# A change to a kernel

A Trainium2 kernel in Tile. Each change is traced through the code before it is run; then its result is given, and at the end why.

## The reference

~~~python
import numpy as np
def setup_inputs():
    return {
        "x": np.random.randn(8192, 8192).astype(np.float32),
    }
def reference(x: np.ndarray) -> np.ndarray:
    a, b = np.split(x, 2, axis=-1)
    return a * (1 / (1 + np.exp(-b)))
import numpy as _np_drawn
_drawn = setup_inputs
def setup_inputs():
    _np_drawn.random.seed(32211537)
    return _drawn()
~~~

## The kernel

This version passes the check below.

~~~python
from contextlib import ExitStack
import concourse.bass as bass
import concourse.tile as tile
from concourse import mybir
from concourse._compat import with_exitstack
P = 128
R = 2
SLOTS = 2
QUARTERS = [slice(k * 1024, (k + 1) * 1024) for k in range(4)]
HALVES = [slice(0, 2048), slice(2048, 4096)]
class _Program:
    def __init__(self, nc, x, out):
        self.nc = nc
        fp32 = mybir.dt.float32
        n_rows, n_cols = x.shape
        self.half = n_cols // 2
        self.n_tiles = n_rows // (P * R) + 1
        bounds = [0, *range(P, n_rows, P * R), n_rows]
        self.r = [(b - a) // P for a, b in zip(bounds, bounds[1:])]
        per = lambda t: [t[a:b].rearrange("(p r) m -> p (r m)", p=P) for a, b in zip(bounds, bounds[1:])]
        self.x, self.out = per(x), per(out)
        self.xs = [nc.alloc_sbuf_tensor(f"x_sb{s}", [P, R * n_cols], fp32).ap() for s in range(SLOTS)]
        self.os = [nc.alloc_sbuf_tensor(f"o_sb{s}", [P, R * self.half], fp32).ap() for s in range(SLOTS)]
        self.loaded = [nc.alloc_semaphore(f"loaded{s}") for s in range(SLOTS)]
        self.ready = [nc.alloc_semaphore(f"ready{s}") for s in range(SLOTS)]
        self.product = nc.alloc_semaphore("product")
        self.sigmoid = nc.alloc_semaphore("sigmoid")
        self.arrived = nc.alloc_semaphore("arrived")
        self.last = nc.alloc_semaphore("last")
        self.to_ready, self.stored = [0] * SLOTS, [0] * SLOTS
        self.products = self.sigmoids = self.lasts = 0
        self.done = {}
    def load(self, i):
        s = i % SLOTS
        ins = self.nc.sync.dma_start(out=self.xs[s][:, : self.r[i] * 2 * self.half], in_=self.x[i])
        ins.then_inc(self.loaded[s], 16)
        if i >= SLOTS:
            ins._wait_ge(self.product, self.done[i - SLOTS])
        return ins
    def work(self, i, pieces):
        nc, s = self.nc, i % SLOTS
        rows = self.xs[s].rearrange("p (r h m) -> p r h m", r=R, h=2)
        packed = self.os[s].rearrange("p (r m) -> p r m", r=R)
        waits = []
        for k, (r, c) in enumerate(pieces):
            b = rows[:, r, 1, c]
            sig = nc.scalar.activation(out=b, in_=b, func=mybir.ActivationFunctionType.Sigmoid)
            if k == 0:
                sig._wait_ge(self.loaded[s], 16 * (i // SLOTS + 1))
                self.to_ready[s] += 1 + self.stored[s]
                waits.append((self.ready[s], self.to_ready[s]))
                sig.then_inc(self.ready[s], 1)
                self.stored[s] = 0
            else:
                self.sigmoids += 1
                waits.append((self.sigmoid, self.sigmoids))
                sig.then_inc(self.sigmoid, 1)
        for (r, c), wait in zip(pieces, waits):
            mul = nc.vector.tensor_mul(out=packed[:, r, c], in0=rows[:, r, 0, c], in1=rows[:, r, 1, c])
            mul._wait_ge(*wait)
            mul.then_inc(self.product, 1)
            self.products += 1
        self.done[i] = self.products
    def store(self, i, lo=0, hi=None, products=None):
        s, final = i % SLOTS, i == self.n_tiles - 1
        hi = self.r[i] * self.half if hi is None else hi
        queue = self.nc.sync if final else self.nc.scalar
        ins = queue.dma_start(out=self.out[i][:, lo:hi], in_=self.os[s][:, lo:hi])
        ins._wait_ge(self.product, self.done[i] if products is None else products)
        if final:
            self.lasts += 16
            ins.then_inc(self.last, 16)
        else:
            self.stored[s] += 16
            ins.then_inc(self.ready[s], 16)
        return ins
    def trace(self):
        n, half = self.n_tiles, self.half
        one = slice(0, 1)
        whole = [(slice(0, R), slice(0, half))]
        fourths = [(slice(r, r + 1), c) for r in range(R) for c in HALVES]
        works = {0: [(one, c) for c in (QUARTERS[0], QUARTERS[1], HALVES[1])], 1: fourths,
                 n - 2: fourths, n - 1: [(one, c) for c in QUARTERS]}
        self.load(1)
        for i in range(n):
            self.work(i, works.get(i, whole))
            if i + SLOTS < n:
                self.load(i + SLOTS)
            self.store(i)
    def close(self):
        nc, s = self.nc, (self.n_tiles - 2) % SLOTS
        for engine in (nc.scalar, nc.vector, nc.sync):
            engine.drain().then_inc(self.arrived, 1)
        nc.gpsimd.wait_ge(self.arrived, 3)
        nc.gpsimd.wait_ge(self.ready[s], self.to_ready[s] + self.stored[s])
        ids = sorted(h.num for h in (*self.loaded, *self.ready, self.product, self.sigmoid, self.arrived))
        assert ids == list(range(ids[0], ids[-1] + 1)) and self.last.num not in ids
        nc.gpsimd.sem_clear(range(ids[0], ids[-1] + 1))
        nc.gpsimd.drain()
        nc.sync.wait_ge(self.last, self.lasts).then_inc(self.last, -self.lasts)
def _launch_early(nc):
    SP = mybir.EngineType.SP
    entry, body = (b.instructions for b in nc.main_func.blocks[:2])
    load = next(i for i in body if i.engine == SP and i.opcode == "DMACopy")
    assert not load.sync_info.on_wait
    body.remove(load)
    where = next(k for k, i in enumerate(entry) if i.engine == SP and i.opcode == "Drain")
    entry.insert(where, load)
@with_exitstack
def kernel_body(
    ctx: ExitStack,
    tc: tile.TileContext,
    x: bass.AP,
    out: bass.AP,
):
    nc = tc.nc
    prog = _Program(nc, x, out)
    tc.info.no_tile_sem_insts.add(prog.load(0).ins.name)
    tc.close()
    tc.compile()
    _launch_early(nc)
    prog.trace()
    prog.close()
_INS = ['x']
_OUTS = [((8192, 4096), 'float32')]
def kernel(**inputs):
    import numpy as _np
    import concourse.bacc as _bacc
    import concourse.tile as _tile
    from concourse import mybir as _mybir
    from concourse.bass_utils import run_bass_kernel_spmd as _run
    nc = _bacc.Bacc("TRN2", target_bir_lowering=False, num_devices=1)
    arrays, args = {}, []
    for name in _INS:
        a = _np.ascontiguousarray(inputs[name])
        if a.dtype.kind in "iu":
            a = a.astype(_np.int64)
        arrays[f"in_{name}_dram"] = a
        args.append(nc.dram_tensor(f"in_{name}_dram", a.shape, _mybir.dt.from_np(a.dtype), kind="ExternalInput").ap())
    for i, (shape, dtype) in enumerate(_OUTS):
        dt = _mybir.dt.from_np(_np.dtype(dtype))
        args.append(nc.dram_tensor(f"out_{i}_dram", shape, dt, kind="ExternalOutput").ap())
    with _tile.TileContext(nc) as tc:
        kernel_body(tc, *args)
    r = _run(nc, [arrays], core_ids=[0])
    got = tuple(r.results[0][f"out_{i}_dram"] for i in range(len(_OUTS)))
    return got[0]
~~~

## The check

Each version is built for the chip and then run in the instruction-level simulator with its race detector on. The run must end, and the outputs must be finite and agree with the reference within bounds. A version can fail by a data race, a semaphore race, a deadlock, NaN or inf, wrong values, a read of memory that it has not written, or a refusal by the build. The simulator fills memory that was never written with NaN and refuses most reads of bytes that still belong to an earlier tile. Tile gives a tile its slot at its first write; tiles of one tag take their slots in the order in which the code first writes them, while other ready work may be reordered; a deadlock over slots is found when the kernel is built. The race detector takes semaphore waits and drains, with what follows from them, as order. Queue order serves between TensorE's matmuls and transposes, except in the row-tile case below; on another engine it does not order a compute instruction's write after an earlier compute instruction's read, whatever the distance. It also counts as data races, when nothing orders them, two engines on one PSUM bank and 32-partition quadrant, reads included; two matmuls from different row tiles of one tiling mode into one bank and quadrant; and two Pool instructions in which different Q7 cores both read or both write the same 16 partitions, the cores being counted from each operand's start partition. A wait on an engine's compute instruction covers its earlier compute instructions. Most reads of SBUF or PSUM bytes last written under another tensor's name are refused, padding included.

## Change 1, to the kernel above

~~~diff
--- before.py
+++ after.py
@@ -5,99 +5,127 @@
 from concourse._compat import with_exitstack
 P = 128
 R = 2
-SLOTS = 2
+HALF = 4096
 QUARTERS = [slice(k * 1024, (k + 1) * 1024) for k in range(4)]
 HALVES = [slice(0, 2048), slice(2048, 4096)]
+GROUPS = 14
+A, B, C = range(3)
 class _Program:
     def __init__(self, nc, x, out):
         self.nc = nc
         fp32 = mybir.dt.float32
         n_rows, n_cols = x.shape
-        self.half = n_cols // 2
-        self.n_tiles = n_rows // (P * R) + 1
-        bounds = [0, *range(P, n_rows, P * R), n_rows]
-        self.r = [(b - a) // P for a, b in zip(bounds, bounds[1:])]
-        per = lambda t: [t[a:b].rearrange("(p r) m -> p (r m)", p=P) for a, b in zip(bounds, bounds[1:])]
-        self.x, self.out = per(x), per(out)
-        self.xs = [nc.alloc_sbuf_tensor(f"x_sb{s}", [P, R * n_cols], fp32).ap() for s in range(SLOTS)]
-        self.os = [nc.alloc_sbuf_tensor(f"o_sb{s}", [P, R * self.half], fp32).ap() for s in range(SLOTS)]
-        self.loaded = [nc.alloc_semaphore(f"loaded{s}") for s in range(SLOTS)]
-        self.ready = [nc.alloc_semaphore(f"ready{s}") for s in range(SLOTS)]
+        assert n_cols == 2 * HALF and n_rows == 2 * P + 4 * P * GROUPS + 6 * P
+        self.slots = [nc.alloc_sbuf_tensor(f"slot{s}", [P, R * n_cols], fp32).ap() for s in range(3)]
+        self.loaded = [nc.alloc_semaphore(f"loaded{s}") for s in range(3)]
+        self.stored = [nc.alloc_semaphore(f"stored{s}") for s in range(3)]
         self.product = nc.alloc_semaphore("product")
         self.sigmoid = nc.alloc_semaphore("sigmoid")
+        self.drained = nc.alloc_semaphore("drained")
         self.arrived = nc.alloc_semaphore("arrived")
         self.last = nc.alloc_semaphore("last")
-        self.to_ready, self.stored = [0] * SLOTS, [0] * SLOTS
-        self.products = self.sigmoids = self.lasts = 0
-        self.done = {}
-    def load(self, i):
-        s = i % SLOTS
-        ins = self.nc.sync.dma_start(out=self.xs[s][:, : self.r[i] * 2 * self.half], in_=self.x[i])
+        self.loads, self.stores = [0] * 3, [0] * 3
+        self.products = self.sigmoids = self.drains = 0
+        def rows(t, lo, r):
+            return t[lo : lo + r * P].rearrange("(p r) m -> p (r m)", p=P)
+        tail = P + 4 * P * GROUPS
+        cut = lambda t: (
+            rows(t, 0, 1),
+            [rows(t, P + 4 * P * g, 4) for g in range(GROUPS)],
+            [rows(t, tail + 2 * P * k, 2) for k in range(3)],
+            rows(t, n_rows - P, 1),
+        )
+        (self.x_first, self.x_groups, self.x_tiles, self.x_last) = cut(x)
+        (self.o_first, self.o_groups, self.o_tiles, self.o_last) = cut(out)
+    def load(self, s, x, at=0, wait=None):
+        n = x.shape[1]
+        ins = self.nc.sync.dma_start(out=self.slots[s][:, at : at + n], in_=x)
         ins.then_inc(self.loaded[s], 16)
-        if i >= SLOTS:
-            ins._wait_ge(self.product, self.done[i - SLOTS])
+        self.loads[s] += 16
+        if wait:
+            ins._wait_ge(*wait)
         return ins
-    def work(self, i, pieces):
-        nc, s = self.nc, i % SLOTS
-        rows = self.xs[s].rearrange("p (r h m) -> p r h m", r=R, h=2)
-        packed = self.os[s].rearrange("p (r m) -> p r m", r=R)
-        waits = []
+    def work(self, s, pieces, to=None, at=0, to_at=0, signal=None):
+        nc = self.nc
+        n_rows = (self.slots[s].shape[1] - at) // (2 * HALF)
+        rows = self.slots[s][:, at:].rearrange("p (r h m) -> p r h m", r=n_rows, h=2)
+        packed = self.slots[s if to is None else to][:, to_at : to_at + n_rows * HALF]
+        packed = packed.rearrange("p (r m) -> p r m", r=n_rows)
+        first = self.sigmoids
         for k, (r, c) in enumerate(pieces):
-            b = rows[:, r, 1, c]
-            sig = nc.scalar.activation(out=b, in_=b, func=mybir.ActivationFunctionType.Sigmoid)
+            gate = rows[:, r, 1, c]
+            sig = nc.scalar.activation(out=gate, in_=gate, func=mybir.ActivationFunctionType.Sigmoid)
             if k == 0:
-                sig._wait_ge(self.loaded[s], 16 * (i // SLOTS + 1))
-                self.to_ready[s] += 1 + self.stored[s]
-                waits.append((self.ready[s], self.to_ready[s]))
-                sig.then_inc(self.ready[s], 1)
-                self.stored[s] = 0
+                sig._wait_ge(self.loaded[s], self.loads[s])
+            sig.then_inc(self.sigmoid, 1)
+            self.sigmoids += 1
+        for k, (r, c) in enumerate(pieces):
+            mul = nc.vector.tensor_mul(out=packed[:, r, c], in0=rows[:, r, 0, c], in1=rows[:, r, 1, c])
+            mul._wait_ge(self.sigmoid, first + k + 1)
+            if signal is None:
+                mul.then_inc(self.product, 1)
+                self.products += 1
             else:
-                self.sigmoids += 1
-                waits.append((self.sigmoid, self.sigmoids))
-                sig.then_inc(self.sigmoid, 1)
-        for (r, c), wait in zip(pieces, waits):
-            mul = nc.vector.tensor_mul(out=packed[:, r, c], in0=rows[:, r, 0, c], in1=rows[:, r, 1, c])
-            mul._wait_ge(*wait)
-            mul.then_inc(self.product, 1)
-            self.products += 1
-        self.done[i] = self.products
-    def store(self, i, lo=0, hi=None, products=None):
-        s, final = i % SLOTS, i == self.n_tiles - 1
-        hi = self.r[i] * self.half if hi is None else hi
-        queue = self.nc.sync if final else self.nc.scalar
-        ins = queue.dma_start(out=self.out[i][:, lo:hi], in_=self.os[s][:, lo:hi])
-        ins._wait_ge(self.product, self.done[i] if products is None else products)
-        if final:
-            self.lasts += 16
+                mul.then_inc(self.loaded[signal], 1)
+                self.loads[signal] += 1
+    def store(self, queue, s, out, at=0, products=None, last=False, **options):
+        n = out.shape[1]
+        ins = queue.dma_start(out=out, in_=self.slots[s][:, at : at + n], **options)
+        ins._wait_ge(self.product, self.products if products is None else products)
+        if last:
             ins.then_inc(self.last, 16)
+        elif queue is self.nc.gpsimd:
+            ins.then_inc(self.stored[s], 16)
+            self.stores[s] += 16
         else:
-            self.stored[s] += 16
-            ins.then_inc(self.ready[s], 16)
-        return ins
+            ins.then_inc(self.drained, 16)
+            self.drains += 16
     def trace(self):
-        n, half = self.n_tiles, self.half
+        nc = self.nc
         one = slice(0, 1)
-        whole = [(slice(0, R), slice(0, half))]
-        fourths = [(slice(r, r + 1), c) for r in range(R) for c in HALVES]
-        works = {0: [(one, c) for c in (QUARTERS[0], QUARTERS[1], HALVES[1])], 1: fourths,
-                 n - 2: fourths, n - 1: [(one, c) for c in QUARTERS]}
-        self.load(1)
-        for i in range(n):
-            self.work(i, works.get(i, whole))
-            if i + SLOTS < n:
-                self.load(i + SLOTS)
-            self.store(i)
+        pair = [(slice(0, R), slice(0, HALF))]
+        halves = [(slice(0, R), c) for c in HALVES]
+        pairs = [(x[:, : 4 * HALF], x[:, 4 * HALF :]) for x in self.x_groups]
+        half = 2 * HALF
+        self.load(A, pairs[0][0])
+        self.load(B, pairs[0][1])
+        self.work(C, [(one, c) for c in (QUARTERS[0], QUARTERS[1], HALVES[1])])
+        self.store(nc.scalar, C, self.o_first)
+        home, other = A, C
+        pairs.append(self.x_tiles)
+        for g in range(GROUPS):
+            self.work(home, pair, signal=B)
+            self.load(other, pairs[g + 1][0], wait=(self.stored[other], self.stores[other]) if g else (self.drained, 16))
+            self.work(B, pair, to=home, to_at=half)
+            self.load(B, pairs[g + 1][1], wait=(self.product, self.products))
+            self.store(nc.gpsimd, home, self.o_groups[g], single_packet=True)
+            home, other = other, home
+        self.work(home, halves)
+        self.load(other, self.x_tiles[2], wait=(self.stored[other], self.stores[other]))
+        self.load(home, self.x_last, at=half, wait=(self.product, self.products))
+        self.store(nc.scalar, home, self.o_tiles[0])
+        self.work(B, halves)
+        self.store(nc.scalar, B, self.o_tiles[1])
+        self.work(other, halves)
+        self.store(nc.scalar, other, self.o_tiles[2])
+        self.work(home, [(one, c) for c in HALVES], at=half, to_at=half)
+        for k, c in enumerate(HALVES):
+            self.store(nc.sync, home, self.o_last[:, c], half + c.start, self.products - 1 + k, last=True)
     def close(self):
-        nc, s = self.nc, (self.n_tiles - 2) % SLOTS
+        nc = self.nc
         for engine in (nc.scalar, nc.vector, nc.sync):
             engine.drain().then_inc(self.arrived, 1)
         nc.gpsimd.wait_ge(self.arrived, 3)
-        nc.gpsimd.wait_ge(self.ready[s], self.to_ready[s] + self.stored[s])
-        ids = sorted(h.num for h in (*self.loaded, *self.ready, self.product, self.sigmoid, self.arrived))
+        for s in (A, C):
+            nc.gpsimd.wait_ge(self.stored[s], self.stores[s])
+        nc.gpsimd.wait_ge(self.drained, self.drains)
+        ids = sorted(
+            h.num for h in (*self.loaded, *self.stored, self.drained, self.product, self.sigmoid, self.arrived)
+        )
         assert ids == list(range(ids[0], ids[-1] + 1)) and self.last.num not in ids
         nc.gpsimd.sem_clear(range(ids[0], ids[-1] + 1))
         nc.gpsimd.drain()
-        nc.sync.wait_ge(self.last, self.lasts).then_inc(self.last, -self.lasts)
+        nc.sync.wait_ge(self.last, 32).then_inc(self.last, -32)
 def _launch_early(nc):
     SP = mybir.EngineType.SP
     entry, body = (b.instructions for b in nc.main_func.blocks[:2])
@@ -115,7 +143,7 @@
 ):
     nc = tc.nc
     prog = _Program(nc, x, out)
-    tc.info.no_tile_sem_insts.add(prog.load(0).ins.name)
+    tc.info.no_tile_sem_insts.add(prog.load(C, prog.x_first).ins.name)
     tc.close()
     tc.compile()
     _launch_early(nc)
~~~

### Trace

1. The diff, hunk by hunk.
- Constants: `SLOTS` goes; `HALF=4096`, `GROUPS=14`, slots A, B, C = 0, 1, 2.
- `__init__`: three tensors `slot0..2` of [128, 16384] fp32 replace `x_sb`/`o_sb`; semaphores `loaded[3]`, `stored[3]`, `drained`; rows are cut into first (r=1), 14 groups (r=4), 3 tiles (r=2), last (r=1).
- `load`: offset `at`, optional wait.
- `work`: products are written into a slot, by default the slot being read; `signal` sends the mul's increment to `loaded[B]`.
- `store`: queue is an argument; GpSimd stores raise `stored[s]`, others `drained` or `last`; `**options` carries `single_packet=True`.
- `trace`: new schedule. `close`: new waits, `last` 32. The early load goes to C.

2. Sizes. 256 + 7168 + 768 = 8192, so the assert holds. tail = 128 + 7168 = 7296; tiles end at 8064 = n_rows − P. SBUF per partition: 3 × 16384 × 4 = 196,608 bytes against about 212,992 usable, 16 KiB spare. Semaphore order is loaded, stored, product, sigmoid, drained, arrived, last, so the ids stay contiguous without `last`. Group x is [128, 32768], split at 16384 into rows 0–1 and 2–3; `o_groups` is [128, 16384], rows 0–1 at 0:8192 and 2–3 at 8192:16384. The layout matches.

3. First tile. `work(C, ...)` with n_rows 2: `rows[:,0,0,c]` = [0:4096] and `packed[:,0,c]` = [0:4096], exactly in place. Only loaded bytes 0:8192 are read. Sigmoids 1–3, products 1–3. The store waits `product>=3` and raises `drained` to 16. The g=0 load into C waits `(self.drained, 16)`, after the store, the muls and their sigmoids. Ordered.

4. `work(home, pair, signal=B)`: one mul with out r0 [0:4096], r1 [4096:8192]; in0 r0 [0:4096], r1 [8192:12288]; in1 r0 [4096:8192], r1 [12288:16384]. Does the r1 output destroy row 0's gate before use? In one ascending stream row 0's gate is consumed before row 1's results are written, and a simulator that reads operands first gets the same values. The Trainium skill, "VectorE: DVE Perf Modes", limits the overlap hazard to the two-port modes, which `tensor_tensor` lacks. One instruction does not race with itself.

5. `work(B, pair, to=home, to_at=half)` writes home [8192:16384], which the home mul read on the same engine. Queue order does not order that write. Chain for g=0: loads[B] = 16, the home mul adds 1, giving 17. B's sigmoid waits `loaded[B]>=17`, which needs the DMA's 16 and the mul's 1. The B mul waits `sigmoid>=5`. The write follows the read through that chain.

6. Can `loaded[B]>=17` be met by other increments? The next load to B waits `product>=4`, the B mul, which comes after this wait. For g=1: 33, then 34 from the home mul; the wait of 34 needs all. That home mul follows the g=0 B mul on VectorE, so its increment cannot arrive before the wait on 17 has passed. For g=13 the wait is 17 × 14 = 238. No ambiguity.

7. `stored`. At g=1 home is C, other is A, stores[A] = 16 from g=0's store; the load into A waits 16. At g=2 the load into C waits stores[C] = 16. The store of home waits `product`, raised by the B mul, which covers the earlier home mul. A's second store (g=2) follows its load, which waited for the first, so each value has one meaning. At g=13 home is C, other A with stores[A] = 112; it loads `x_tiles[0]` into A and `x_tiles[1]` into B. After the loop home = A, other = C.

8. `single_packet=True` on a GpSimd DMA: the Trainium skill does not say what this option allows, and the builder's lines are not printed. No verdict rests on it. SWDGE and HWDGE increments use separate semaphores here (`stored` against `drained`, `loaded`).

9. `self.work(home, halves)`, with `halves = [(slice(0, R), c) for c in HALVES]`, two pieces on slot A, in place. Sigmoids first:
- sig0 (c=0:2048) reads and writes [4096:6144] and [12288:14336], raising `sigmoid` to first+1.
- sig1 (c=2048:4096) reads and writes [6144:8192] and [14336:16384], first+2.
Muls:
- mul0 waits first+1, writes [0:2048] and packed r1 = [4096:6144]; reads [0:2048], [8192:10240], [4096:6144], [12288:14336].
- mul1 waits first+2, writes [2048:4096] and [6144:8192]; reads [2048:4096], [10240:12288], [6144:8192], [14336:16384].
Does mul0 touch sig1's bytes? [4096:6144] against [6144:8192]: disjoint. Does mul1 read what mul0 wrote, or write what mul0 read? All ranges are disjoint. Each of row 0's gates is consumed inside the mul that overwrites it.

10. Tail loads. `load(other, x_tiles[2])` into C waits stores[C] = 112, g=13's store. `load(home, x_last, at=half)` writes A [8192:16384] and waits `product>=19` (3 + 14 + 2), covering mul0 and mul1 and through them both sigmoids. The store of `o_tiles[0]` reads A [0:8192], disjoint from that load. loads[A]: the wait for `x_tiles[0]` is ordered before the `x_last` load via product 19, so two DMAs never share `loaded[A]` in flight.

11. `work(B, halves)`: loads[B] = 238 + 16 = 254, from the load that waited `product>=17`. In place on B, same geometry as step 9; store waits 21. `work(other, halves)` on C, store waits 23. These three stores raise `drained` to 64; only `close` waits on the total. The early wait on 16 precedes them, since they depend on work downstream of C's g=0 load.

12. Last tile: at=8192, n_rows = 1; a = [8192:12288], gate = [12288:16384], packed = [8192:12288]. Pieces are disjoint and in place. Products 24, 25; the stores wait `products - 1 + k` = 24 and 25, reading 8192+c.start for 2048 columns. `last` reaches 32, matching `close`.

13. Deadlock. ScalarE's g=0 order: C sigmoids, store (needs product 3 only), then group sigmoids. SP at trip g: load other needs the store of g−1, which needs the B mul of g−1; load B needs the B mul of g, whose inputs were loaded earlier on SP. In the tail, each ACT store waits on muls whose sigmoids precede it. No cycle.

14. `close`. The clear follows drains of ACT, DVE and SP, plus `stored` 112/112 and `drained` 64. Every load increment was consumed by a sigmoid wait before ACT's drain. GpSimd's own product waits precede the clear on its queue, and their stores are awaited.

15. Weighing. No unordered access, ambiguous wait or cycle turned up. The riskiest new access is the B mul writing home [8192:16384] over bytes the home mul read; `mul.then_inc(self.loaded[signal], 1)` with the sigmoid's wait on `loaded[B]` closes it. The unseen handling of `single_packet` remains a residual risk. The forecast is a pass.

Verdict before the run: it passes the check (chance of passing: 72 in 100).

### Result

The version failed with a semaphore race.

~~~text
SemaphoreRace: Pool (I-222) drains, which waits for semaphore $103  to reach 112, the software DGE's count for the DMAs it queued on it, but the semaphore is at 0 after being decremented or cleared by Pool (I-221) without a dma_reset: on hardware Pool is still waiting (dma_reset the semaphore before clearing it).
~~~

## Trying a fix

The message says that Pool's drain I-222 waits for semaphore $103 to reach 112, the count the software DGE holds for it, while I-221 has put it back to 0. The group stores now go out through `self.store(nc.gpsimd, ...)`, whose line `ins.then_inc(self.stored[s], 16)` is new; before, no store used that queue. Fourteen groups alternate between A and C, seven each: 7 × 16 = 112, so $103 is likely one of these two `stored` semaphores. `close` waits for both totals, then `sem_clear` zeroes them and `nc.gpsimd.drain()` follows. The wait proves the data landed, but the clear leaves the DGE's own count at 112. A repair can reset that count after the waits and before the clear, for both semaphores. Moving the drain earlier would leave the stale count behind.

~~~diff
--- before.py
+++ after.py
@@ -124,4 +124,5 @@
         )
         assert ids == list(range(ids[0], ids[-1] + 1)) and self.last.num not in ids
+        nc.gpsimd.dma_reset(range(ids[0], ids[-1] + 1))
         nc.gpsimd.sem_clear(range(ids[0], ids[-1] + 1))
         nc.gpsimd.drain()
~~~

The reset covers the same contiguous range as the clear, so both `stored` semaphores that count to 112 are included, and the drain then has no stale target. It stands behind the waits for `arrived`, `stored` and `drained`, so no counted DMA is in flight; `last` lies outside the range. The risks are the call's argument form, which no printed line shows, and a later fault hidden by this one. The message's own naming of `dma_reset` outweighs them. Chance of passing: 83 in 100.

The patched version passed the check.

The pass bears out the cause and the call's argument form, which no printed line had shown; the patched version was not run on a chip. The patch cures the fault: the count is reset after the waits for the stores and before the clear. It gives up no overlap and no part of the change. That an earlier drain "would leave the stale count behind" remains an inference, since no run tried it.

## Why change 1 failed

The deciding rule comes from the message: a Pool drain waits for a semaphore to reach the software DGE's count for the DMAs queued on it, and a clear without `dma_reset` leaves that wait unmet. The message states that on hardware Pool would still be waiting, which is a hang.

The clear and the drain also stand in the passing kernel. There every DMA was issued from `nc.sync` or `nc.scalar`, so Pool had queued nothing on the cleared semaphores.

The trace in hindsight. Step 14 stopped short. It checked what precedes the clear: "GpSimd's own product waits precede the clear on its queue, and their stores are awaited." It never visited the next instruction, `nc.gpsimd.drain()`, and left unasked what that drain waits for now that Pool issues DMAs.

The printed code showed the new combination. Step 8 noted that software-DGE increments go to `stored`, and step 2 placed `stored` inside the contiguous range that `sem_clear` zeroes. The message gave the exact rule after the trace was written, but this pattern, absent from the passing kernel, warranted an open question and a lower chance. Step 15 put the residual risk on `single_packet`, which the patched version leaves in place and which passed. The counts 112, 238, 254, 64 and products 17 to 25 recount correctly.

To carry over. When a change moves DMAs onto the GpSimd queue, check whether their completion semaphores are cleared or decremented, here by `sem_clear`, before a `nc.gpsimd.drain()`; by the message, such semaphores need `dma_reset` first.
